# A change to a kernel

A Trainium2 kernel in raw Bass. Each change is traced through the code before it is run; then its result is given, and at the end why.

## The inputs

From the reference program:

~~~python
D_MODEL = 1024
BATCH = 1
SEQ = 1024
DEPTH = 1
DEC_BATCH = 8
DEC_SEQ = 1
PAST_LEN = 2048
PAGE_SIZE = 128
HEAD_DIM = 64
N_HEADS = D_MODEL // HEAD_DIM
N_KV_HEADS = 4
GROUP = N_HEADS // N_KV_HEADS
D_ATTN = N_HEADS * HEAD_DIM
D_KV = N_KV_HEADS * HEAD_DIM
D_RNN = D_MODEL
RNN_BLOCKS = 16
RNN_BLOCK = D_RNN // RNN_BLOCKS
RNN_CONV = 4
RG_C = 8.0
D_FF = ((8 * D_MODEL // 3 + 127) // 128) * 128
FFN_CONV = 3
META_TOKENS = 16
BLOCK = 128
EPS = 1e-6
SB_SCALE = 1.0 / math.sqrt(HEAD_DIM)
SB_BIAS_INIT = -8.0
D_IN = D_ATTN + 2 * D_KV + 2 * D_RNN + 2 * D_MODEL
SPLITS = (D_ATTN, D_ATTN + D_KV, D_ATTN + 2 * D_KV, D_ATTN + 2 * D_KV + D_RNN,
          D_ATTN + 2 * D_KV + 2 * D_RNN)
kernel_name = 'hybrid_stickbreak_rglru_convffn_step'
~~~

The reference program's inputs, by name, type and shape:

~~~text
x_prompt: float32 [1, 1024, 1024]
x_sample: float32 [8, 1, 1024]
cache_k: float32 [1, 160, 128, 4, 64]
cache_v: float32 [1, 160, 128, 4, 64]
page_table: int32 [8, 16]
state_rnn_h: float32 [1, 8, 1024]
state_rnn_conv: float32 [1, 8, 3, 1024]
state_ffn_conv: float32 [1, 8, 2, 5632]
meta_tokens: float32 [16, 1024]
g_mix: float32 [1, 1024]
w_in: float32 [1, 1024, 5632]
sb_bias: float32 [1, 16]
w_rnn_conv: float32 [1, 4, 1024]
b_rnn_conv: float32 [1, 1024]
w_rgate: float32 [1, 16, 64, 64]
b_rgate: float32 [1, 1024]
w_igate: float32 [1, 16, 64, 64]
b_igate: float32 [1, 1024]
rglru_lambda: float32 [1, 1024]
w_out: float32 [1, 1024, 1024]
g_ffn: float32 [1, 1024]
w_up: float32 [1, 1024, 5632]
w_ffn_conv: float32 [1, 3, 5632]
b_ffn_conv: float32 [1, 5632]
w_down: float32 [1, 2816, 1024]
g_final: float32 [1024]
~~~

## The kernel

This version passes the check below. Parts that the changes do not touch are left out, as marked.

~~~python
import concourse.bass as bass
from concourse import mybir
from contextlib import ExitStack
F32, F32R, BF16, I32 = mybir.dt.float32, mybir.dt.float32r, mybir.dt.bfloat16, mybir.dt.int32
ALU, ACT = mybir.AluOpType, mybir.ActivationFunctionType
P = 128
D = 1024
KT = D // P
SEQ, META, DEC = 1024, 16, 8
HD, HEADS, KVH = 64, 16, 4
PROMPT = META + SEQ
FIRST = DEC
LAST = DEC + PROMPT
# ... lines 14 to 23 left out
R_CONVSTATE, R_H0, R_CONVW, R_CONVB, R_BR, R_BI, R_LAM, R_GMIX, R_GFFN, N_ROWS = 0, 24, 32, 36, 37, 38, 39, 40, 41, 42
F_STATE, F_W, F_B, F_ROWS = 0, 16, 19, 20
# ... lines 26 to 29 left out
def nth(turn, per_turn, index, credit=0):
    return turn * per_turn + (index + 1 + credit)
class Chain:
    def __init__(self, eng, sem):
        self.eng, self.sem, self.base, self.n = eng, sem, 0, 0
    def turn(self, base, i, per_turn):
        self.base, self.n = base + i * per_turn, 0
    def mark(self, ins):
        ins.then_inc(self.sem, 1)
        self.n += 1
    def step(self, ins):
        self.mark(ins)
        self.eng.wait_ge(self.sem, self.base + self.n)
# ... lines 43 to 52 left out
def phase_qkv(nc, g, sem):
    ctx = ExitStack()
    with ctx:
        sb = lambda name, shape, dt=F32: ctx.enter_context(nc.sbuf_tensor(name, shape, dt))
# ... lines 57 to 91 left out
        proj_out = sem("a_proj_out")
# ... lines 93 to 99 left out
        act_step = sem("a_act_step")
# ... lines 101 to 104 left out
        with nc.Block() as block:
            @block.sync
            def _(sp):
# ... lines 108 to 143 left out
                for t in range(TILES):
                    sp.wait_ge(kv_out, t + 1)
                    done = kv_stored[t % 4]
# ... lines 147 to 157 left out
                    else:
                        sp.dma_start(g.v_scr[r:r + P, :], kv_tok[:, t % 4, 256:512]).then_inc(done, 16)
                def q_pair(i, last):
                    for s in range(2):
# ... lines 162 to 167 left out
                        for h in range(2):
                            sp.dma_start(g.q_scr[bass.ds(i * 4 + 2 * s + h, 1), :, :].rearrange("a p c -> p (a c)"),
                                         q_stage[HD * h:HD * (h + 1), s, FIRST:LAST]).then_inc(q_stored[s], 16)
# ... lines 171 to 181 left out
            def _(pool):
# ... lines 183 to 195 left out
                pool.memset(g.n_hi[:, :, LAST:COLS].bitcast(F32), 0.0).then_inc(consts, 1)
                pool.memset(g.n_lo[:, :, LAST:COLS].bitcast(F32), 0.0).then_inc(consts, 1)
                def low_part(slot, index):
                    pool.wait_ge(w_hi_ready, index)
                    pool.tensor_tensor(w_lo[:, slot, :, :], w_raw[:, slot, :, :],
                                       w_hi[:, slot, :, :].bitcast(F32), ALU.subtract).then_inc(w_lo_ready, 1)
# ... lines 202 to 205 left out
            def _(act):
                own = Chain(act, act_step)
                act.sem_inc(proj_out, 2)
# ... lines 209 to 219 left out
                def evacuate(bank, index, out, scale):
                    act.wait_ge(proj_done, index + 6)
                    act.activation(out, proj[:, bank, 0:CW], ACT.Copy, scale=scale).then_inc(proj_out, 1)
# ... lines 223 to 227 left out
                for t in range(TILES + 1):
                    if t < TILES:
                        _, nr = token_tile(t)
                        act.wait_ge(meaned, t + 1)
                        act.activation(stat[0:nr, 2, t:t + 1], stat[0:nr, 1, t:t + 1], ACT.Sqrt).then_inc(rooted, 1)
# ... lines 233 to 243 left out
                act.activation(lam[:, 0, :], g.par[:, :, R_LAM], ACT.Abs).then_inc(act_step, 1)
                kv_piece(1)
                act.wait_ge(act_step, 1)
                act.activation(lam[:, 1, :], lam[:, 0, :], ACT.Exp, scale=-1.0).then_inc(lam_exp, 1)
# ... lines 248 to 265 left out
            def _(dve):
                own = Chain(dve, dve_step)
                def mean(t):
                    _, nr = token_tile(t)
                    dve.wait_ge(squared, t + 1)
                    dve.tensor_scalar(stat[0:nr, 1, t:t + 1], stat[0:nr, 0, t:t + 1], 1.0 / D, EPS,
                                      ALU.mult, ALU.add).then_inc(meaned, 1)
                mean(0)
                for t in range(TILES + 2):
                    if t + 1 < TILES:
                        mean(t + 1)
                    if t < TILES:
# ... lines 278 to 280 left out
                        dve.tensor_scalar(x_tok[0:nr, t, :], x_tok[0:nr, t, :], stat[0:nr, 2, t:t + 1], None,
                                          ALU.mult).then_inc(normed, 1)
# ... lines 283 to 287 left out
                    if 1 <= t <= TILES:
# ... lines 289 to 293 left out
                        dve.tensor_tensor(tmp[:, u % 2, :, 0:nr], xt[:, u % 2, :, 0:nr],
                                          g.par[:, :, R_GMIX:R_GMIX + 1].to_broadcast([P, KT, nr]),
                                          ALU.mult).then_inc(scaled, 1)
                    if t >= 2:
# ... lines 298 to 300 left out
                        dve.tensor_tensor(g.n_lo[:, :, c0:c0 + nr], tmp[:, u % 2, :, 0:nr],
                                          g.n_hi[:, :, c0:c0 + nr].bitcast(F32), ALU.subtract).then_inc(lo_ready, 1)
                    if t in (5, 7):
                        n = (t - 5) // 2
                        dve.wait_ge(w_hi_ready, n + 1)
                        dve.tensor_tensor(w_lo[:, n, :, :], w_raw[:, n, :, :], w_hi[:, n, :, :].bitcast(F32),
                                          ALU.subtract).then_inc(w_lo_ready, 1)
# ... lines 308 to 332 left out
                def q_pair(i):
                    for s in range(2):
                        dve.wait_ge(proj_out, nth(i, 6, 12 + 3 * s + 2, 2))
# ... lines 336 to 351 left out
            def _(pe):
                pe.sem_inc(proj_done, 6)
                pe.wait_ge(consts, 3)
                def first_piece(p, k0, k1):
                    j, c = FIRST_PIECES[p]
                    if k0 == 0:
# ... lines 358 to 361 left out
                        pe.wait_ge(proj_out, p + 1)
# ... lines 363 to 387 left out
                def tile(slot, index, first_chunk, base):
                    pe.wait_ge(w_lo_ready, index + 2)
                    for c in range(CHUNKS):
                        n = first_chunk + c
                        pe.wait_ge(proj_out, base + n + 1)
# ... lines 393 to 397 left out
                pe.wait_ge(proj_out, 2 + 12)
# ... lines 399 to 409 left out
QB = 64
# ... lines 411 to 431 left out
def key_blocks(b):
    if b % 2:
        first = META + QB
        return [(m, first + P * (m - 1), P) for m in range(1, (b - 1) // 2 + 1)] + [(0, 0, first)]
# ... lines 436 to 464 left out
CHUNK_ORDER = [(w, c) for w in ("xr", "ga") for c in range(CHUNKS)] + \
    [("gr", 0), ("gr", 1), ("rg", 0), ("rg", 1), ("gr", 2), ("gb", 0), ("rg", 2), ("ig", 0), ("gb", 1), ("ig", 1),
     ("gb", 2), ("ig", 2)]
CHUNK_BANK = (0, 1, 0, 1, 0, 1, 0, 1, 0, 0, 1, 0, 1, 1, 0, 0, 1, 0)
CHUNK_BEFORE = (-1, -2, 0, 1, 2, 3, 4, 5, 6, 8, 7, 9, 10, 12, 11, 14, 13, 15)
CHUNK_NS = len(CHUNK_ORDER)
GATE_FIRST = CHUNK_ORDER.index(("rg", 0))
TILE_LAST = tuple(CHUNK_ORDER.index((w, CHUNKS - 1)) for w in ("xr", "ga", "gr"))
GATE_AT = {10: 8, 11: 9, 13: 12, 14: 13, 15: 15, 16: 17}
EARLY_OUT = {15: (14,)}
def spread():
    pieces = [(n, k) for n, (what, _) in enumerate(CHUNK_ORDER) if what not in ("rg", "ig") for k in range(KT)]
    places, at = [], 0
    for s in range(SLOTS):
        count = 6 if s < 8 or s % 3 == 0 else 5
        here, at = pieces[at:at + count], at + count
        place = []
        for n, k in here:
# ... lines 483 to 485 left out
                place.append((n, k, k + 1))
        places.append(place)
    assert at == len(pieces)
    return places
PLACES = spread()
# ... lines 491 to 502 stand in the diff
        self.g = g
# ... lines 504 to 511 stand in the diff
                self.g.mix[:, bass.ds(i + 1, 1), :].rearrange("p a c -> p (a c)"))
    def act_step(self, act, i, out, in_, func, after=None, **kw):
        if after is not None:
            act.wait_ge(self.tail_act, nth(i, TAIL, after))
# ... lines 516 to 546 stand in the diff
        here, ga = self.views(i)
# ... lines 548 to 576 stand in the diff
    ctx = ExitStack()
    with ctx:
        sb = lambda name, shape, dt=F32: ctx.enter_context(nc.sbuf_tensor(name, shape, dt))
        pb = lambda name, shape: ctx.enter_context(nc.psum_tensor(name, shape, F32))
        w_raw = g.w_raw
        w_hi = sb("b_w_hi", [P, 2, KT, P], F32R)
# ... lines 583 to 590 left out
        bias = sb("b_bias", [P, 1])
        ident_b = sb("b_ident_b", [P, P], BF16)
        w_t = sb("b_w_t", [P, 4, 4, P])
        xr, xc, gr, gb, rg, ig, pc, rc = (branch.xr, branch.xc, branch.gr, branch.gb, branch.rg, branch.ig,
                                          branch.pc, branch.rc)
# ... lines 596 to 626 left out
        proj_out = sem("b_proj_out")
# ... lines 628 to 637 left out
        av_out = sem("b_av_out")
# ... lines 639 to 650 left out
        xc_ready = sem("b_xc_ready")
        act_step = sem("b_act_step")
        dve_step = sem("b_dve_step")
# ... lines 654 to 656 left out
        with nc.Block() as block:
            @block.sync
            def _(sp):
                def load_w(slot, index, col):
                    sp.wait_ge(w_lo_ready, index)
                    sp.dma_start(w_raw[:, slot, :, :], w_view[:, :, bass.ds(col, P)]).then_inc(w_in[slot], 16)
# ... lines 663 to 704 left out
                def turn_loads(i, group, fresh, following):
# ... lines 706 to 712 left out
                    sp.wait_ge(proj_done, nth(i, CHUNK_NS, CHUNK_NS - 1))
# ... lines 714 to 759 left out
            def _(pool):
# ... lines 761 to 765 left out
                for n, (part, value) in enumerate(((gate_w[:, :, :], 0.0), (xc[:, LAST:COLS], 0.0), (zd_wide[:, :, :], 0.0), (spd[:, :, PAGES:PAGES + 1], 0.0))):
                    pool.wait_ge(inits, n + 2)
                    pool.memset(part, value).then_inc(inits, 1)
            @block.scalar
            def _(act):
                own = Chain(act, act_step)
                act.sem_inc(proj_out, 2)
# ... lines 773 to 782 left out
                high_part(0, CHUNK_NS, 16)
                act.preload_act_table_set("natural_log_exp_and_others")
                def score_out(i, s, first):
# ... lines 786 to 788 left out
                    if not first or s >= 2:
                        act.wait_ge(arg_ready, nth(i, SLOTS, s - 2, 1))
                    if not first or s > LAG:
                        act.wait_ge(wt_turned, nth(i, GROUPS, group_of(s - LAG, 0) - 1, GROUPS))
                    if b == 16:
                        act.activation(so[:, 1024:nk], p_z_last, ACT.Abs, bias=bias[:, 0:1])
                        act.activation(zs[:, 1024:nk], p_z_last, ACT.Identity, bias=bias[:, 0:1])
# ... lines 796 to 799 left out
                    own.mark(act.activation(so, pz, ACT.Abs, bias=bias[:, 0:1]))
                    act.activation(zs, pz, ACT.Identity, bias=bias[:, 0:1]).then_inc(z_copied, 1)
                def chunk_out(i, n, first):
                    what, c = CHUNK_ORDER[n]
                    cols = slice(CW * c, CW * (c + 1))
                    if what == "ga":
                        out = g.mix[:, bass.ds(i + 1, 1), cols].rearrange("p a c -> p (a c)")
# ... lines 807 to 815 stand in the diff
                    act.wait_ge(arg_ready, nth(i, SLOTS, s, 1))
                    act.activation(z[:, z_cols(s)], z[:, z_cols(s)], ACT.Exp).then_inc(w_ready, 1)
                def slots(i, first):
# ... lines 819 to 840 stand in the diff
                            own.step(act.activation(softd[:, :, :], softd[:, :, :], ACT.Exp, scale=-1.0))
                            act.activation(softd[:, :, :], softd[:, :, :], ACT.Ln, bias=1.0).then_inc(softd_done, 1)
                        for n in EARLY_OUT.get(s, ()):
                            chunk_out(i, n, first)
                        so = sums[:, soft_cols(s)]
                        act.wait_ge(act_step, own.base + own.n)
                        own.step(act.activation(so, so, ACT.Exp, scale=-1.0))
                        act.activation(so, so, ACT.Ln, bias=1.0).then_inc(soft_done, 1)
# ... lines 849 to 856 stand in the diff
                    assert own.n == 2 * SLOTS + 3
                slots(0, True)
                with act.Fori(1, KT, 1) as i:
                    slots(i, False)
                weights(KT, -2)
                weights(KT, -1)
                act.wait_ge(proj_out, nth(KT, CHUNK_NS, -1, 2))
                branch.act_gates(act, KT - 1)
            @block.vector
            def _(dve):
                own = Chain(dve, dve_step)
                for s, n in ((summed, 2), (arg_ready, 1), (wt_out, 2), (av_out, 1), (att_out, 1), (vd_copied, 1)):
# ... lines 869 to 874 stand in the diff
                def low_part(slot, index):
                    dve.wait_ge(w_hi_ready, index)
                    dve.tensor_tensor(w_lo[:, slot, :, :], w_raw[:, slot, :, :],
                                      w_hi[:, slot, :, :].bitcast(F32), ALU.subtract).then_inc(w_lo_ready, 1)
                low_part(0, 1)
                def turn_out(i, s, n):
                    b, q0, nq, nk = unit(s)
                    q = group_of(s, n)
                    here, rows = len(key_groups(b)[n]), min(nk, P)
                    dve.wait_ge(wt_turned, nth(i, GROUPS, q, GROUPS))
                    dve.wait_ge(av_group, nth(i, GROUPS, w_t_before(q), GROUPS))
                    dve.tensor_copy(w_t[0:rows, W_T_AT[q % GROUPS], 0:here, :],
                                    p_wt[0:rows, p_wt_at(q), 0:here, :]).then_inc(wt_out, 1)
                def values_out(i, s):
# ... lines 889 to 891 left out
                    dve.tensor_copy(g.mix[:, bass.ds(i if s >= 0 else i - 1, 1), FIRST + q0:FIRST + q0 + nq]
# ... lines 893 to 897 left out
                def summing(i, u):
# ... lines 899 to 901 left out
                    dve.tensor_tensor_scan(pos[:, ::-1], so[:, ::-1], pos[:, ::-1], 0.0, ALU.add, ALU.add)\
                       .then_inc(summed, 1)
                def argument(i, u):
                    dve.wait_ge(summed, nth(i, SLOTS, u, 2))
                    dve.tensor_tensor(z[:, z_cols(u)], z[:, z_cols(u)], sums[:, pos_cols(u)],
                                      ALU.subtract).then_inc(arg_ready, 1)
# ... lines 908 to 931 stand in the diff
                            own.step(ins)
                        else:
                            ins.then_inc(xc_ready, 1)
                CONV_STEPS = 8 + 2 + 2
                def decode(i, s):
                    if s == 11:
                        dve.wait_ge(softd_done, nth(i, 1, 0))
                        dve.tensor_tensor(spd[:, :, 0:PAGES], softd[:, :, :], posd[:, :, :],
                                          ALU.add).then_inc(posd_done, 1)
# ... lines 941 to 943 left out
                        dve.tensor_tensor_scan(flat(laterd)[:, 0:n - 1][:, ::-1],
                                               flat(g.page_mask)[:, 0:n - 1][:, ::-1],
                                               flat(spd)[:, 1:n][:, ::-1], 0.0,
                                               ALU.mult, ALU.add).then_inc(laterd_done, 1)
                    if s == 12:
                        dve.wait_ge(td_done, nth(i, 1, 0))
                        dve.tensor_tensor(zd, zd, p_td, ALU.subtract).then_inc(argd_ready, 1)
                def decode_scores_out(i):
                    dve.wait_ge(zd_done, nth(i, 8, 7))
                    dve.tensor_tensor(zd, p_zd, g.bias_all[:, :].unsqueeze(2).to_broadcast([P, HEADS, PAGES]),
                                      ALU.add).then_inc(zd_read, 1)
# ... lines 955 to 959 left out
                def decode_values_out(i):
                    dve.wait_ge(vd_picked, nth(i, 1, -1))
                    dve.sem_inc(passed, 1)
                    for odd in range(2):
                        rows = slice(HD * odd, HD * (odd + 1))
                        last = dve.tensor_copy(g.att_dec[rows, :, bass.ds(i - 1, 1)], p_pick[rows, :].unsqueeze(2))
                    last.then_inc(att_out, 1)
                def slots(i, first):
                    if first:
                        own.turn(0, 0, 0)
                    else:
                        own.turn(-TAIL_STEPS - LATE_STEPS, i, CONV_STEPS + TAIL_STEPS + LATE_STEPS)
                    for s in range(SLOTS):
                        u, v = s - 1, s - LAG
                        groups = len(key_groups(unit(v)[0])) if v >= 0 or not first else 0
                        if v >= 1 or not first:
# ... lines 976 to 982 stand in the diff
                            decode_scores_out(i)
                        if u >= 0 or not first:
                            positive(i, u)
                            summing(i, u)
                        for n in range(min(groups, 2)):
                            turn_out(i, v, n)
                        if u >= 0 or not first:
                            argument(i, u)
                        for n in range(2, groups):
                            turn_out(i, v, n)
                        if s in W_AT:
# ... lines 994 to 999 stand in the diff
                                branch.late(dve, own, i - 1, part)
                        conv(i, s)
                    assert own.n == CONV_STEPS + (0 if first else TAIL_STEPS + LATE_STEPS), own.n
                slots(0, True)
                with dve.Fori(1, KT, 1) as i:
                    slots(i, False)
                own.turn(-TAIL_STEPS - LATE_STEPS, KT, CONV_STEPS + TAIL_STEPS + LATE_STEPS)
                for s in range(LAG + 1):
                    values_out(KT, s - LAG - 1)
                    if s == 1:
                        decode_sum_out(KT)
                    if s == 0:
                        positive(KT, -1)
                        summing(KT, -1)
                        argument(KT, -1)
# ... lines 1015 to 1021 stand in the diff
                own.step(dve.tensor_tensor(g.mix[:, 0:KT - 1, 0:DEC], g.mix[:, 0:KT - 1, 0:DEC],
                                           g.gate_dec[:, 0:KT - 1, :], ALU.add))
            @block.tensor
            def _(pe):
                for s, n in ((proj_done, CHUNK_NS), (qk_done, SLOTS), (wt_turned, GROUPS), (av_group, GROUPS),
                             (page_used, 2)):
# ... lines 1028 to 1030 left out
                def scores(i, s):
# ... lines 1032 to 1035 left out
                    pe.wait_ge(q_arr[Q_AT[s]], 32 * nth(i, len(users), users.index(s)))
# ... lines 1037 to 1135 left out
                def project_piece(i, n, k0, k1):
                    what, c = CHUNK_ORDER[n]
                    if k0 == 0:
                        pe.wait_ge(proj_out, nth(i, CHUNK_NS, CHUNK_BEFORE[n], 2))
                    if what in ("rg", "ig"):
                        if n == GATE_FIRST:
                            pe.wait_ge(xc_ready, nth(i, 1, 0))
# ... lines 1143 to 1146 left out
                        tile = ("xr", "ga", "gr", "gb").index(what)
# ... lines 1148 to 1184 left out
def phase_out(nc, g, branch, sem):
    ctx = ExitStack()
    with ctx:
        sb = lambda name, shape, dt=F32: ctx.enter_context(nc.sbuf_tensor(name, shape, dt))
# ... lines 1189 to 1193 left out
        xn = branch.gr[:, 0:D]
        tmp = branch.rg[:, 0:D].rearrange("p (k c) -> p k c", c=P)
# ... lines 1196 to 1212 left out
        with nc.Block() as block:
            @block.sync
            def _(sp):
                def load_x(t):
# ... lines 1217 to 1219 left out
                    if t < 2:
                        sp.wait_ge(branch.tail_done, KT)
# ... lines 1222 to 1244 left out
            def _(pool):
                for k in range(KT):
                    pool.wait_ge(wo_hi_ready, k + 1)
                    pool.tensor_tensor(wo_lo[:, k, :], wo_raw[:, k % 2, :], wo_hi[:, k, :].bitcast(F32),
                                       ALU.subtract).then_inc(wo_lo_ready, 1)
            @block.scalar
            def _(act):
                def mix_high(k):
                    if k == KT - 1:
                        act.wait_ge(branch.tail_done, KT)
                        act.wait_ge(dec_added, 1)
                    act.activation(g.n_hi[:, k, 0:LAST], g.mix[:, k, 0:LAST], ACT.Copy, scale=0.5).then_inc(mix_hi, 1)
                for k in range(KT):
                    if k == 1:
                        mix_high(0)
                        mix_high(1)
# ... lines 1261 to 1272 stand in the diff
                    c0, nr = token_tile(t)
                    act.wait_ge(added, t + 1)
                    if t:
                        act.wait_ge(squared, t)
                    act.activation(p_junk[0:nr, :], x1[t % 2][0:nr, :], ACT.Square,
                                   accum_out=stat[0:nr, 0, t:t + 1]).then_inc(squared, 1)
                    act.wait_ge(meaned, t + 1)
                    act.activation(stat[0:nr, 2, t:t + 1], stat[0:nr, 1, t:t + 1], ACT.Sqrt).then_inc(rooted, 1)
                    act.wait_ge(scaled, t + 1)
                    r0 = 0 if t else FDEC
                    act.activation(g.n_hi[:, :, c0 + r0:c0 + nr], tmp[:, :, r0:nr], ACT.Copy).then_inc(hi_ready, 1)
            @block.vector
# ... lines 1285 to 1292 stand in the diff
                    dve.wait_ge(mix_hi, k + 1)
                    dve.scalar_tensor_tensor(g.n_lo[:, k, 0:LAST], g.mix[:, k, 0:LAST], 0.5,
                                             g.n_hi[:, k, 0:LAST].bitcast(F32), ALU.mult,
                                             ALU.subtract).then_inc(mix_lo, 1)
                dve.wait_ge(branch.tail_done, KT)
                for t in range(TILES):
# ... lines 1299 to 1301 left out
                    dve.tensor_tensor(x1[t % 2][0:nr, :], p_x1[0:nr, t % 2, :], x1[t % 2][0:nr, :],
                                      ALU.add).then_inc(added, 1)
                    dve.wait_ge(squared, t + 1)
                    dve.tensor_scalar(stat[0:nr, 1, t:t + 1], stat[0:nr, 0, t:t + 1], 1.0 / D, EPS,
                                      ALU.mult, ALU.add).then_inc(meaned, 1)
# ... lines 1307 to 1311 left out
                    dve.tensor_scalar(xn[0:nr, :], x1[t % 2][0:nr, :], stat[0:nr, 2, t:t + 1], None,
                                      ALU.mult).then_inc(normed, 1)
# ... lines 1314 to 1317 left out
                    for to, src, n in ((0, 0, nr),) if t else ((FDEC, 0, DEC), (FTOK, FTOK, nr - FTOK)):
                        last = dve.tensor_tensor(tmp[:, :, to:to + n], p_xt[:, :, src:src + n],
                                                 g.par[:, :, R_GFFN:R_GFFN + 1].to_broadcast([P, KT, n]), ALU.mult)
                    last.then_inc(scaled, 1)
                    dve.wait_ge(hi_ready, t + 1)
                    dve.tensor_tensor(g.n_lo[:, :, c0 + r0:c0 + nr], tmp[:, :, r0:nr],
                                      g.n_hi[:, :, c0 + r0:c0 + nr].bitcast(F32), ALU.subtract).then_inc(lo_ready, 1)
# ... lines 1325 to 1364 left out
def phase_ffn(nc, g, sem):
    ctx = ExitStack()
    with ctx:
        sb = lambda name, shape, dt=F32: ctx.enter_context(nc.sbuf_tensor(name, shape, dt))
# ... lines 1369 to 1407 left out
        with nc.Block() as block:
            @block.sync
            def _(sp):
                def load_up(slot, index, i, u):
                    sp.wait_ge(lo_ready, index)
                    sp.dma_start(w_raw[:, slot, :, :], up_view[:, :, bass.ds(up_col(i, u), P)]).then_inc(w_arr[slot], 16)
                def load_down(slot, index, i, n):
                    sp.wait_ge(lo_ready, index)
                    sp.dma_start(w_raw[:, slot, :, :].rearrange("p k c -> p (k c)"),
                                 g.w_down[0, bass.ds(i * (FPAIR * P) + P * n, P), :]).then_inc(w_arr[slot], 16)
# ... lines 1418 to 1436 left out
            def _(pool):
                pool.sem_inc(lo_ready, 2)
                def low_up(slot, index, raw):
                    pool.wait_ge(hi_up, index)
                    pool.tensor_tensor(w_lo[:, slot, :, :], w_raw[:, raw, :, :],
                                       w_hi[:, slot, :, :].bitcast(F32), ALU.subtract).then_inc(lo_ready, 1)
                def low_down(n, index, raw):
                    pool.wait_ge(hi_down, index)
                    pool.tensor_tensor(wd_lo[:, n, :], w_raw[:, raw, :, :].rearrange("p k c -> p (k c)"),
                                       wd_hi[:, n, :].bitcast(F32), ALU.subtract).then_inc(lo_ready, 1)
# ... lines 1447 to 1457 left out
                for n in range(2):
                    pool.wait_ge(hi_down, 2 * TURNS - 1 + n)
                    pool.tensor_tensor(w_lo[:, n, :, :], w_raw[:, 1 - n, :, :], w_hi[:, n, :, :].bitcast(F32),
                                       ALU.subtract).then_inc(lo_ready, 1)
            @block.scalar
            def _(act):
# ... lines 1464 to 1481 left out
                def gelu(i, n):
                    act.wait_ge(conv_done, nth(i, 4, 2 * n, 2))
                    act.activation(cv[:, 0, FDEC:LAST], cv[:, 0, FDEC:LAST], ACT.Gelu_apprx_tanh).then_inc(gelu_done, 1)
                def high_a(m, n):
                    act.wait_ge(prod_done, nth(m, FPAIR, n, 2))
                    act.activation(a_hi[:, n, FDEC:LAST], prod[:, n, FDEC:LAST], ACT.Copy).then_inc(a_hi_ready, 1)
# ... lines 1488 to 1527 left out
            def _(dve):
# ... lines 1529 to 1532 left out
                def conv(i, u):
# ... lines 1534 to 1536 left out
                    par = fpar[:, bass.ds(tile, 1), :].rearrange("p a r -> p (a r)")
                    own.step(dve.tensor_copy(fp[:, :], par))
                    cw = lambda j: fp[:, F_W + j:F_W + j + 1]
                    cb = fp[:, F_B:F_B + 1]
                    here = g.u_out[:, bass.ds(tile, 1), :].rearrange("p a r -> p (a r)")
# ... lines 1542 to 1550 left out
                    dve.scalar_tensor_tensor(c[:, FTOK:LAST], x[:, FTOK - 2:LAST - 2], cw(0),
                                             c[:, FTOK:LAST], ALU.mult, ALU.add).then_inc(conv_done, 1)
                def gated(i, n):
                    dve.wait_ge(gelu_done, nth(i, FPAIR, n))
                    dve.wait_ge(conv_done, nth(i, 4, 2 * n + 1, 2))
                    dve.tensor_tensor(prod[:, n, FDEC:LAST], cv[:, 0, FDEC:LAST], cv[:, 1, FDEC:LAST],
                                      ALU.mult).then_inc(prod_done, 1)
                    dve.wait_ge(prod_done, nth(i, FPAIR, n, 2))
                def low_a(m):
                    for n in range(FPAIR):
                        dve.wait_ge(a_hi_ready, nth(m, FPAIR, n))
                        dve.tensor_tensor(a_lo[:, n, FDEC:LAST], prod[:, n, FDEC:LAST], a_hi[:, n, FDEC:LAST].bitcast(F32),
                                          ALU.subtract).then_inc(a_lo_ready, 1)
                    dve.wait_ge(a_lo_ready, nth(m, FPAIR, 1, 1))
                def add_down(m, chunks):
                    for n in chunks:
# ... lines 1567 to 1569 left out
                        dve.tensor_tensor(to, to, p_down[:, n % 4, 0:FW], ALU.add).then_inc(down_out, 1)
# ... lines 1571 to 1641 left out
def phase_last(nc, g, sem):
    ctx = ExitStack()
    with ctx:
        sb = lambda name, shape, dt=F32: ctx.enter_context(nc.sbuf_tensor(name, shape, dt))
# ... lines 1646 to 1666 left out
        with nc.Block() as block:
# ... lines 1668 to 1741 left out
            def _(pe):
                for t in range(TILES):
# ... lines 1744 to 1750 left out
                    for n in kept_after(t):
                        src, first, to = kept[n]
# ... lines 1753 to 1768 left out
def hybrid_step(nc, a, o):
    ctx = ExitStack()
    with ctx:
        sb = lambda name, shape, dt=F32: ctx.enter_context(nc.sbuf_tensor(name, shape, dt))
        sem = lambda name: ctx.enter_context(nc.semaphore(name))
# ... lines 1774 to 1776 left out
        g.mix = sb("mix", [P, KT + 1, COLS])
# ... lines 1778 to 1781 left out
        g.par = sb("par", [P, KT, N_ROWS])
        g.rates = sb("rates", [P, 4, KT])
# ... lines 1784 to 1790 left out
        g.h_out = sb("h_out", [P, KT, DEC + 1])
        g.att_dec = sb("att_dec", [P, KT, DEC])
        g.gate_dec = sb("gate_dec", [P, KT, DEC])
# ... lines 1794 to 1801 left out
        with ExitStack() as branch_ctx:
            branch = Branch(nc, branch_ctx, g, sem)
# ... lines 1804 to 1818 left out
def kernel(**inputs):
# ... lines 1820 to 1824 left out
    for name in _INS:
        x = np.ascontiguousarray(inputs[name])
        arrays[f"in_{name}"] = x
        ins[name] = nc.dram_tensor(f"in_{name}", x.shape, mybir.dt.from_np(x.dtype), kind="ExternalInput").ap()
# ... lines 1829 to 1833 left out
~~~

## The check

Each version is built for the chip and then run in the instruction-level simulator with its race detector on. The run must end, and the outputs must be finite and agree with the reference within bounds. A version can fail by a data race, a semaphore race, a deadlock, NaN or inf, wrong values, a read of memory that it has not written, or a refusal by the build. The simulator fills memory that was never written with NaN and refuses most reads of bytes that still belong to an earlier tile. The race detector takes semaphore waits and drains, with what follows from them, as order. Queue order serves between TensorE's matmuls and transposes, except in the row-tile case below; on another engine it does not order a compute instruction's write after an earlier compute instruction's read, whatever the distance. It also counts as data races, when nothing orders them, two engines on one PSUM bank and 32-partition quadrant, reads included; two matmuls from different row tiles of one tiling mode into one bank and quadrant; and two Pool instructions in which different Q7 cores both read or both write the same 16 partitions, the cores being counted from each operand's start partition. A wait on an engine's compute instruction covers its earlier compute instructions. Most reads of SBUF or PSUM bytes last written under another tensor's name are refused, padding included.

## Change 1, to the kernel above

~~~diff
--- before.py
+++ after.py
@@ -491,12 +491,15 @@
 W_AT = (1, 4, 8, 13)
 V_STEPS = {14: (0, 1), 15: (2, 3), 16: (4, 5), 17: (6, 7)}
 PAGES_AT = {**{s + 1: (s + 2,) for s in range(8)}, 14: (10, 11), 15: (12, 13)}
-LATE_AT = {1: (0,), 3: (1,), 4: (2,), 5: (3,), 6: (4,)}
+ACT_LATE_AT = {0: 0, 1: 1, 2: 2, 5: 3}
+LATE_AT = {1: (0,), 3: (1,), 4: (2,), 6: (3,), 8: (4,), 10: (5, 6)}
 def chunks_of(s):
     return [n for n, _, k1 in PLACES[s] if k1 == KT] + ([GATE_AT[s]] if s in GATE_AT else [])
 assert [n for s in range(SLOTS) for n in chunks_of(s)] == list(range(CHUNK_NS))
-T_GR, T_GA, T_GB, T_R, T_I, T_Y, T_SQRT, T_LN, T_A, T_RS, TAIL = range(11)
-TAIL_STEPS, LATE_STEPS = 1, 10
+T_GR, T_GB, T_R, T_GA, T_I, T_Y, T_A, T_LN2, T_LN, T_ROOT, TAIL = range(11)
+S_IN, S_LOG, S_ROOT, S_STATE, STAGES = range(5)
+TAIL_STEPS, LATE_STEPS = 1, 7
+TINY = 1e-18
 class Branch:
     def __init__(self, nc, ctx, g, sem):
         sb = lambda name, shape: ctx.enter_context(nc.sbuf_tensor(name, shape, F32))
@@ -504,8 +507,8 @@
         self.xr, self.xc, self.gr, self.gb, self.rg, self.ig = (
             sb(f"r_{name}", [P, COLS]) for name in ("xr", "xc", "gr", "gb", "rg", "ig"))
         self.pc = sb("r_pc", [P, N_ROWS])
-        self.rc = sb("r_rc", [P, 4])
-        self.gated, self.root_used, self.tail_done = sem("r_gated"), sem("r_root_used"), sem("r_tail_done")
+        self.rc = sb("r_rc", [P, 5])
+        self.gated, self.stage, self.tail_done = sem("r_gated"), sem("r_stage"), sem("r_tail_done")
         self.tail_act = sem("r_tail_act")
     def views(self, i):
         return (self.g.mix[:, bass.ds(i, 1), :].rearrange("p a c -> p (a c)"),
@@ -516,31 +519,34 @@
         act.activation(out, in_, func, **kw).then_inc(self.tail_act, 1)
     def act_gates(self, act, i):
         _, ga = self.views(i)
-        gr, gb, rg = self.gr, self.gb, self.rg
+        gr, gb, rg, ig, rc = self.gr, self.gb, self.rg, self.ig, self.rc
         self.act_step(act, i, gr[:, :], gr[:, :], ACT.Gelu_apprx_tanh)
+        self.act_step(act, i, gb[:, :], gb[:, :], ACT.Tanh, scale=0.5)
+        self.act_step(act, i, rg[:, :], rg[:, :], ACT.Tanh, bias=rc[:, 2:3], scale=0.5)
         self.act_step(act, i, ga, ga, ACT.Tanh, scale=0.5)
-        self.act_step(act, i, gb[:, :], gb[:, :], ACT.Tanh, scale=0.5)
-        self.act_step(act, i, rg[:, :], rg[:, :], ACT.Tanh, bias=self.rc[:, 2:3], scale=0.5)
-    def act_rate(self, act, i):
-        gr, rg, ig, rc = self.gr, self.rg, self.ig, self.rc
         self.act_step(act, i, ig[:, :], ig[:, :], ACT.Tanh, bias=rc[:, 3:4], scale=0.5)
         act.wait_ge(self.gated, nth(i, 1, 0))
         self.act_step(act, i, gr[:, :], rg[:, :], ACT.Tanh, T_R, bias=rc[:, 1:2], scale=rc[:, 1:2])
-    def act_roots(self, act, i):
-        gr = self.gr
-        self.act_step(act, i, self.xr[:, :], gr[:, :], ACT.Sqrt, T_Y, scale=2.0)
         act.preload_act_table_set("natural_log_exp_and_others")
-        self.act_step(act, i, gr[:, :], gr[:, :], ACT.Ln, T_SQRT, bias=1.0)
-    def act_late(self, act, i, s):
-        if s == 0:
-            self.act_step(act, i, self.rg[:, :], self.rg[:, :], ACT.Exp, bias=self.rc[:, 0:1], scale=self.rc[:, 0:1])
-        if s == 1:
-            self.act_step(act, i, self.gr[:, :], self.gr[:, :], ACT.Exp, T_LN, scale=-0.5)
-    def gate(self, dve, own, i):
-        _, ga = self.views(i)
+    def act_late(self, act, i, part):
+        xc, gr, rg, rc = self.xc, self.gr, self.rg, self.rc
+        if part == 0:
+            self.act_step(act, i, rg[:, :], rg[:, :], ACT.Exp, bias=rc[:, 0:1], scale=rc[:, 0:1])
+        if part == 1:
+            act.wait_ge(self.stage, nth(i, STAGES, S_IN))
+            self.act_step(act, i, xc[:, 0:LAST], gr[:, 0:LAST], ACT.Ln, T_Y, bias=rc[:, 4:5], scale=2.0)
+        if part == 2:
+            self.act_step(act, i, gr[:, 0:LAST], gr[:, 0:LAST], ACT.Ln, T_LN2, bias=1.0)
+        if part == 3:
+            act.wait_ge(self.stage, nth(i, STAGES, S_LOG))
+            self.act_step(act, i, gr[:, 0:LAST], gr[:, 0:LAST], ACT.Exp, scale=0.5)
+    def gate(self, dve, i):
         dve.wait_ge(self.tail_act, nth(i, TAIL, T_GB))
         dve.scalar_tensor_tensor(self.gb[:, :], self.gb[:, :], 1.0, self.gr[:, :], ALU.add,
                                  ALU.mult).then_inc(self.gated, 1)
+    def gate_dec(self, dve, own, i):
+        _, ga = self.views(i)
+        dve.wait_ge(self.tail_act, nth(i, TAIL, T_GA))
         own.step(dve.tensor_scalar(self.g.gate_dec[:, bass.ds(i, 1), :].rearrange("p a c -> p (a c)"),
                                    ga[:, 0:DEC], 1.0, None, ALU.add))
     def late(self, dve, own, i, part):
@@ -548,29 +554,34 @@
         g, xr, xc, gr, gb, rg, ig = self.g, self.xr, self.xc, self.gr, self.gb, self.rg, self.ig
         if part == 0:
             dve.wait_ge(self.tail_act, nth(i, TAIL, T_I))
-            own.step(dve.scalar_tensor_tensor(ig[:, :], ig[:, :], 1.0, xc[:, :], ALU.add, ALU.mult))
-            dve.wait_ge(self.tail_act, nth(i, TAIL, T_SQRT))
-            dve.scalar_tensor_tensor(ig[:, :], ig[:, :], 0.5, xr[:, :], ALU.mult, ALU.mult)\
-               .then_inc(self.root_used, 1)
+            dve.scalar_tensor_tensor(ig[:, :], ig[:, :], 1.0, xc[:, :], ALU.add, ALU.mult).then_inc(self.stage, 1)
         if part == 1:
-            own.mark(dve.scalar_tensor_tensor(here[:, FIRST:LAST], ga[:, FIRST:LAST], 1.0,
+            own.step(dve.scalar_tensor_tensor(here[:, FIRST:LAST], ga[:, FIRST:LAST], 1.0,
                                               here[:, FIRST:LAST], ALU.add, ALU.mult))
-            dve.wait_ge(self.root_used, nth(i, 1, 0))
-            dve.wait_ge(self.tail_act, nth(i, TAIL, T_RS))
-            own.step(dve.tensor_tensor(ig[:, :], ig[:, :], gr[:, :], ALU.mult))
         if part == 2:
+            dve.wait_ge(self.tail_act, nth(i, TAIL, T_LN))
+            dve.tensor_tensor(gr[:, 0:LAST], xc[:, 0:LAST], gr[:, 0:LAST], ALU.subtract).then_inc(self.stage, 1)
+        if part == 3:
+            dve.wait_ge(self.tail_act, nth(i, TAIL, T_ROOT))
+            dve.wait_ge(self.stage, nth(i, STAGES, S_LOG))
+            dve.scalar_tensor_tensor(ig[:, 0:LAST], ig[:, 0:LAST], 0.5, gr[:, 0:LAST], ALU.mult, ALU.mult)\
+               .then_inc(self.stage, 1)
+        if part == 4:
+            dve.wait_ge(self.stage, nth(i, STAGES, S_ROOT))
             own.mark(dve.tensor_tensor_scan(ig[:, FIRST:LAST], rg[:, FIRST:LAST], ig[:, FIRST:LAST], 0.0,
                                             ALU.mult, ALU.add))
-            own.step(dve.tensor_tensor(rg[:, 0:DEC], rg[:, 0:DEC], self.pc[:, R_H0:R_H0 + DEC], ALU.mult))
+            own.step(dve.tensor_tensor(rg[:, 0:DEC], rg[:, 0:DEC],
+                                       g.par[:, bass.ds(i, 1), R_H0:R_H0 + DEC].rearrange("p a r -> p (a r)"),
+                                       ALU.mult))
             own.step(dve.tensor_tensor(ig[:, 0:DEC], ig[:, 0:DEC], rg[:, 0:DEC], ALU.add))
             own.mark(dve.tensor_copy(g.h_out[:, bass.ds(i, 1), 0:DEC].rearrange("p a c -> p (a c)"),
                                      ig[:, 0:DEC]))
-            own.step(dve.tensor_copy(g.h_out[:, bass.ds(i, 1), DEC:DEC + 1].rearrange("p a c -> p (a c)"),
-                                     ig[:, LAST - 1:LAST]))
-        if part == 3:
+            dve.tensor_copy(g.h_out[:, bass.ds(i, 1), DEC:DEC + 1].rearrange("p a c -> p (a c)"),
+                            ig[:, LAST - 1:LAST]).then_inc(self.stage, 1)
+        if part == 5:
             own.step(dve.tensor_tensor(gb[:, 0:LAST], gb[:, 0:LAST], ig[:, 0:LAST], ALU.mult))
             own.step(dve.tensor_copy(here[:, 0:DEC], gb[:, 0:DEC]))
-        if part == 4:
+        if part == 6:
             dve.tensor_tensor(here[:, FIRST:LAST], gb[:, FIRST:LAST], here[:, FIRST:LAST],
                               ALU.add).then_inc(self.tail_done, 1)
 def phase_mix(nc, g, branch, sem):
@@ -807,9 +818,13 @@
                     else:
                         out = {"xr": xr, "gr": gr, "gb": gb, "rg": rg, "ig": ig}[what][:, cols]
                     if n == 0 and not first:
-                        act.wait_ge(branch.root_used, nth(i, 1, 0) - 1)
-                    if n == 6 and not first:
-                        act.wait_ge(branch.tail_done, nth(i, 1, 0) - 1)
+                        act.wait_ge(xc_ready, nth(i, 1, 0) - 1)
+                    if what in ("gr", "rg", "gb") and c == 0 and not first:
+                        done = {"gr": S_ROOT, "rg": S_STATE}
+                        if what in done:
+                            act.wait_ge(branch.stage, nth(i - 1, STAGES, done[what]))
+                        else:
+                            act.wait_ge(branch.tail_done, nth(i, 1, 0) - 1)
                     act.wait_ge(proj_done, nth(i, CHUNK_NS, n, CHUNK_NS))
                     act.activation(out, p_proj[:, CHUNK_BANK[n], 0:CW], ACT.Copy).then_inc(proj_out, 1)
                 def weights(i, s):
@@ -819,22 +834,21 @@
                     own.turn(0, i, 2 * SLOTS + 3)
                     own.step(act.activation(bias[:, 0:1], g.bias_pair[:, bass.ds(i, 1)], ACT.Copy))
                     for s in range(SLOTS):
+                        if s == 0 and not first:
+                            weights(i, -2)
+                            act.wait_ge(proj_out, nth(i, CHUNK_NS, -1, 2))
+                            branch.act_gates(act, i - 1)
                         score_out(i, s, first)
                         if 2 <= s <= 9:
                             act.wait_ge(page_used, nth(i, 16, s - 2, 2))
                             act.activation(k_t[:, :, :].rearrange("p a c -> p (a c)"), p_kt[:, :],
                                            ACT.Copy).then_inc(kt_out, 1)
-                        if not first or s >= 2:
+                        if s >= 2 or s == 1 and not first:
                             weights(i, s - 2)
                         if s in W_AT:
                             t = W_AT.index(s)
                             high_part((t + 1) % 2, nth(i, CHUNK_NS, CHUNK_NS - 1) if t == 0
                                       else nth(i, CHUNK_NS, TILE_LAST[t - 1], CHUNK_NS), 16 * (nth(i, 2, (0, 1, 1, 2)[t])))
-                        if s == 0 and not first:
-                            act.wait_ge(proj_out, nth(i, CHUNK_NS, -1, 2))
-                            branch.act_gates(act, i - 1)
-                            branch.act_rate(act, i - 1)
-                            branch.act_roots(act, i - 1)
                         if s == 11:
                             act.wait_ge(zd_read, nth(i, 1, 0))
                             own.step(act.activation(softd[:, :, :], zd[:, :, :], ACT.Abs))
@@ -849,8 +863,8 @@
                         for n in chunks_of(s):
                             if n not in EARLY_OUT.get(s, ()):
                                 chunk_out(i, n, first)
-                        if not first:
-                            branch.act_late(act, i - 1, s)
+                        if not first and s in ACT_LATE_AT:
+                            branch.act_late(act, i - 1, ACT_LATE_AT[s])
                         if s == 13:
                             act.wait_ge(argd_ready, nth(i, 1, 0))
                             act.activation(zd[:, :, :], zd[:, :, :], ACT.Exp).then_inc(wd_ready, 1)
@@ -869,6 +883,7 @@
                     dve.sem_inc(s, n)
                 dve.wait_ge(inits, 6)
                 dve.wait_ge(masks, 3)
+                dve.memset(rc[:, 4:5], TINY)
                 for n in range(4):
                     dve.tensor_copy(pick[32 * n:32 * (n + 1), :],
                                     g.ident[32 * n:32 * (n + 1), 32 * n:32 * n + HEADS]).then_inc(masks, 1)
@@ -908,24 +923,24 @@
                 def conv(i, s):
                     cw = lambda j: pc[:, R_CONVW + j:R_CONVW + j + 1]
                     cb = pc[:, R_CONVB:R_CONVB + 1]
-                    if s == 4:
+                    if s == 5:
                         own.mark(dve.tensor_copy(pc[:, :], g.par[:, bass.ds(i, 1), :].rearrange("p a r -> p (a r)")))
-                        own.mark(dve.tensor_copy(rc[:, :], g.rates[:, :, bass.ds(i, 1)].rearrange("p r a -> p (r a)")))
+                        own.mark(dve.tensor_copy(rc[:, 0:4], g.rates[:, :, bass.ds(i, 1)].rearrange("p r a -> p (r a)")))
                         dve.wait_ge(proj_out, nth(i, CHUNK_NS, 2, 2))
                         own.mark(dve.tensor_copy(g.x_out[:, bass.ds(i, 1), 0:DEC].rearrange("p a c -> p (a c)"),
                                                  xr[:, 0:DEC]))
                         own.step(dve.tensor_copy(g.x_out[:, bass.ds(i, 1), DEC:DEC + 3].rearrange("p a c -> p (a c)"),
                                                  xr[:, LAST - 3:LAST]))
                         own.step(dve.tensor_scalar(xc[:, 0:DEC], xr[:, 0:DEC], cw(3), cb, ALU.mult, ALU.add))
+                        own.step(dve.memset(xr[:, FIRST - 3:FIRST], 0.0))
+                        own.step(dve.tensor_scalar(xc[:, FIRST:LAST], xr[:, FIRST:LAST], cw(3), cb,
+                                                   ALU.mult, ALU.add))
+                    if s == 6:
                         for j in range(3):
                             own.step(dve.scalar_tensor_tensor(xc[:, 0:DEC], pc[:, R_CONVSTATE + j:R_CONVSTATE + 24:3],
                                                               cw(j), xc[:, 0:DEC], ALU.mult, ALU.add))
-                    if s == 6:
-                        own.step(dve.memset(xr[:, FIRST - 3:FIRST], 0.0))
-                        own.step(dve.tensor_scalar(xc[:, FIRST:LAST], xr[:, FIRST:LAST], cw(3), cb,
-                                                   ALU.mult, ALU.add))
-                    if s in (7, 8, 9):
-                        j = 9 - s
+                    if s in (6, 7, 9):
+                        j = (6, 7, 9)[::-1].index(s)
                         ins = dve.scalar_tensor_tensor(xc[:, FIRST:LAST], xr[:, FIRST - 3 + j:LAST - 3 + j], cw(j),
                                                        xc[:, FIRST:LAST], ALU.mult, ALU.add)
                         if j:
@@ -976,7 +991,6 @@
                             values_out(i, v - 1)
                         if s == 1 and not first:
                             decode_sum_out(i)
-                            branch.gate(dve, own, i - 1)
                         if s == 4 and not first:
                             decode_values_out(i)
                         if s == 10:
@@ -994,6 +1008,10 @@
                             low_part((W_AT.index(s) + 1) % 2, nth(i, 4, W_AT.index(s) + 1))
                         decode(i, s)
                         if not first:
+                            if s == 0:
+                                branch.gate(dve, i - 1)
+                            if s == 1:
+                                branch.gate_dec(dve, own, i - 1)
                             if s == LAG:
                                 dve.wait_ge(av_out, nth(i, SLOTS, -1, 1))
                             for part in LATE_AT.get(s, ()):
@@ -1015,7 +1033,8 @@
                     for n in range(len(key_groups(unit(s - LAG)[0])) if s < LAG else 0):
                         turn_out(KT, s - LAG, n)
                 decode_values_out(KT)
-                branch.gate(dve, own, KT - 1)
+                branch.gate(dve, KT - 1)
+                branch.gate_dec(dve, own, KT - 1)
                 dve.wait_ge(att_out, KT + 1)
                 own.step(dve.tensor_tensor(g.gate_dec[:, :, :], g.gate_dec[:, :, :], g.att_dec[:, :, :], ALU.mult))
                 dve.wait_ge(branch.tail_done, KT - 1)
@@ -1261,12 +1280,10 @@
                     act.wait_ge(w_arr[k % 2], 16 * (k // 2 + 1))
                     act.activation(wo_hi[:, k, :], wo_raw[:, k % 2, :], ACT.Copy).then_inc(wo_hi_ready, 1)
                     if k == 1:
-                        branch.act_rate(act, KT - 1)
+                        for part in range(3):
+                            branch.act_late(act, KT - 1, part)
                     if k == 2:
-                        branch.act_roots(act, KT - 1)
-                    if k == 3:
-                        for s in range(2):
-                            branch.act_late(act, KT - 1, s)
+                        branch.act_late(act, KT - 1, 3)
                     if 1 <= k < KT - 1:
                         mix_high(k + 1)
                 for t in range(TILES):
@@ -1285,8 +1302,8 @@
             def _(dve):
                 own = Chain(dve, dve_step)
                 for k in range(KT):
-                    if 1 <= k <= 5:
-                        branch.late(dve, own, KT - 1, k - 1)
+                    for part in ((), (0,), (1, 2), (3,), (4,), (5, 6), (), ())[k]:
+                        branch.late(dve, own, KT - 1, part)
                     if k == 5:
                         dve.tensor_tensor(g.mix[:, KT - 1, 0:DEC], g.mix[:, KT - 1, 0:DEC],
                                           g.gate_dec[:, KT - 1, :], ALU.add).then_inc(dec_added, 1)
~~~

### Trace

1. Diff inventory.
- Constants: LATE_AT has 7 parts, ACT_LATE_AT has 4; tail_act order is renumbered (TAIL 10), STAGES=4, LATE_STEPS=7.
- Branch: `rc` grows to 5 columns; semaphore `root_used` becomes `stage`.
- act_gates, act_late, gate, gate_dec, late: sqrt(2y)/sqrt(1+y) becomes exp(0.5(ln(2y+TINY)-ln(1+y))), using `xc` and `gr`.
- chunk_out: new guards on xr, gr, rg, gb.
- ACT slots: weights(-2) and the gates move ahead of score_out(0).
- DVE: memset of rc[:,4:5]; conv is regrouped; gate at s=0, gate_dec at s=1.
- Tail and phase_out: late parts are redistributed.

2. tail_act numbering. act_gates issues gr 0, gb 1, rg 2, ga 3, ig 4, y 5. act_late issues rg Exp 6, xc Ln 7, gr Ln 8, gr Exp 9. These match T_GR, T_GB, T_R, T_GA, T_I, T_Y, T_A, T_LN2, T_LN, T_ROOT. Ten per turn equals TAIL.

3. stage numbering. Parts 0, 2, 3, 4 each increment once, in the order S_IN, S_LOG, S_ROOT, S_STATE. Tile 0 gives 1 to 4 and tile 7 gives 29 to 32. All increments are on DVE, so no different increment can meet a wait.

4. Own counts on DVE. conv: s=5 has 3 marks and 4 steps (7), s=6 has 3+1, s=7 has 1; total 12 = CONV_STEPS, and s=9 feeds xc_ready. `(6, 7, 9)[::-1].index(s)` gives j=2,1,0. Late: part 1 one, part 4 four, part 5 two, total 7. gate_dec adds 1. The base for i=1 is -8+20=12, and for KT it is 152 = 12+7*20. The assert holds.

5. Value. With y=tanh(x) and a²=exp(-2x), 1-a²=2y/(1+y). Part 2 subtracts ln(1+y) in `gr` from ln(2y) in `xc`; Exp at scale 0.5 gives the root. y=0 gives ln(1e-18), which is finite. Part 3 multiplies by 0.5, which completes the input sigmoid. The values agree.

6. Is rc[:,4:5] written and ordered before the ACT bias read? `dve.memset(rc[:, 4:5], TINY)` has no increment, but act_late part 1 waits S_IN, a later DVE instruction, and that covers it. The per-turn copy now touches only rc[:,0:4]. g.rates has four rows, so the shapes match.

7. Does that copy at conv s=5 overtake ACT reads of the previous tile's rates? The last such reader is part 0 (number 6). DVE part 2 at s=4 waits T_LN (number 8) first. Closed. `pc` is overwritten too, but h0 now comes from g.par.

8. xc as scratch. ACT writes xc[:,0:LAST] after S_IN, so DVE's part 0 read is done. PE's gate matmuls on xc ended before the last chunk evacuation, which waits proj_done. Padding LAST:COLS keeps the Pool zero. DVE part 2 reads xc at s=4 and conv rewrites it at s=5. Queue order does not serve there, yet the x_out `own.step` before the first xc write waits on a later DVE instruction, covering the read.

9. xr. The square root no longer lives there. chunk 0 of turn i waits xc_ready >= i, signalled by conv j=0, the last reader of xr. At i=1 that is 1. In conv, memset xr[5:8] follows the stepped read of xr[0:8].

10. gr, rg, gb, ig before evacuation. `PLACES` and `GATE_AT` put chunk 6 at slot 9, chunk 8 at slot 10, chunk 11 at slot 13, chunk 13 at slot 14.

11. ACT on itself: y reads rg, then part 0 writes rg in place with no `after`. Is the write ordered after the read? In slot 0, score_out marks act_step later than y, and `act.wait_ge(act_step, own.base + own.n)` precedes part 0. This covers y. For tile 7 the two lie in different Blocks. The boundary code is not printed, but ACT also passes the S_IN wait only after part 0, so that wait does not help. In phase_out, mix_high(k) for k=0,1 waits nothing shown.

12. Continuing step 11: the end of phase_mix's Block has to order many other cross-block reuses (phase_out reads mix without its producers' waits). Mix rows 0 and 1 are read by mix_high at once, so the blocks are evidently separated. The Trainium skill does not say what a Block's end does; a drain orders the rg read.

13. ga in mix[i]. gate_dec waits T_GA. Part 1 at s=3 follows part 0's T_I wait and is now `own.step`, so its read of ga is complete before values_out overwrites that row. The av_out wait at s==LAG still precedes part 1 if LAG is 3; the line is left out, though part 1 keeps its old slot.

14. Deadlock in slot 0. ACT: weights(-2) needs argument(-2) from DVE slot 16 of the previous turn. Gates then block on `gated`. DVE reaches gate at the end of s=0 after argument(-1), whose soft_done came in the previous turn, and turn_out(-3), whose w_ready was also given earlier. Neither needs score_out(0). gate waits T_GB, issued before ACT's gated wait. No cycle on printed lines; PE's slot order is partly left out.

15. Later cross waits. ACT s=1 end needs DVE s=1 end: that needs soft of slot 0, high_part at s=1 (earlier on ACT) and turning of slot -2 (w_ready given). ACT s=5 needs DVE s=4, which needs T_LN from ACT s=2. weights(-1) runs at s=1. All run forward.

16. Tail. ACT does both weights, then the gates; DVE reaches gate(KT-1), then gate_dec with T_GA issued before the gated wait. Phase_out: ACT k=1 does mix_high(0),(1), then parts 0 to 2; DVE needs mix_hi 1 for k=0 and gives S_IN at k=1. ACT k=2 part 3 needs S_LOG from DVE k=2, which needs mix_hi 2 only. tail_done 8 comes at DVE k=5, before mix_high(7). Closed.

17. DVE inside late: part 3 waits S_LOG, covering part 0's ig; part 4 waits S_ROOT; the h_out copy of LAST-1 follows steps that cover the scan. Part 5 follows steps covering gate's gb. The gr Tanh overwrite waits `gated`, after DVE read gelu.

18. Weighing. Counts, waits and values all agree. The riskiest new access is the use of xc as logarithm scratch between two convolutions; S_IN closes its start and the x_out `own.step` closes its end. Leftover doubt lies in omitted PE lines and in the aliases of phase_out. The forecast is a pass.

Verdict before the run: it passes the check (chance of passing: 85 in 100).

### Result

The version passed the check. It also gave the right result on a Trainium2 chip.

## Why change 1 passed

A near version failed with a data race:

~~~text
RaceCondition: Single-core race (core 0)
WRITE(mix) without proper synchronization with prior op READ(mix) which is DVE instruction #241, but this WRITE is only synchronized with DVE instructions through #239.
Prior Instruction I-5439 : DVE TensorScalarPtr out=[dt.float32@mix_set:R[DVE_tmp_5437][[9450, 128], [1, 1040]]] in=[dt.float32@mix_set:R[DVE_tmp_5444][[9450, 128], [1, 1040]], 1, dt.float32@mix_set:R[DVE_tmp_5437][[9450, 128], [1, 1040]]] op0=AluOpType.add reverse0=False op1=AluOpType.mult reverse1=False apply_transpose=False is_tensor_scalar_addr=False is_scalar_tensor_tensor=True is_tensor_tensor_scan=False negate_second_output=False  update:S[b_dve_step]++1
[cut]
~~~

From that version to this one:

~~~diff
--- before.py
+++ after.py
@@ -557,5 +557,5 @@
             dve.scalar_tensor_tensor(ig[:, :], ig[:, :], 1.0, xc[:, :], ALU.add, ALU.mult).then_inc(self.stage, 1)
         if part == 1:
-            own.mark(dve.scalar_tensor_tensor(here[:, FIRST:LAST], ga[:, FIRST:LAST], 1.0,
+            own.step(dve.scalar_tensor_tensor(here[:, FIRST:LAST], ga[:, FIRST:LAST], 1.0,
                                               here[:, FIRST:LAST], ALU.add, ALU.mult))
         if part == 2:
~~~

The easiest place to break is the row `ga` of tile i-1, which is `g.mix` row i. Part 1 of `late` reads it at slot 3 of turn i. For units of the current turn, `values_out` later writes `g.mix[:, bass.ds(i if s >= 0 else i - 1, 1), ...]`, the same row, also on DVE. The check's stated rule is that queue order on DVE does not order a write after an earlier read.

Before the change, part 1 ended in the `own.step` on the `ig`/`gr` product, whose wait covered the marked read. The change removes that product, so part 1 must wait for itself: `own.step(dve.scalar_tensor_tensor(here[:, FIRST:LAST], ga[:, FIRST:LAST], ...`.

The near version had `own.mark` there. Its message names that instruction as the unordered reader: `op0=AluOpType.add`, `op1=AluOpType.mult`, two `mix` inputs and `update:S[b_dve_step]++1`, as DVE #241, with the write ordered only through #239. The message does not print the writer; `values_out` is the likely one. Part 2's wait on `tail_act` at slot 4 did not cover the read. With `step`, DVE waits for the count that the reader itself raises, so every later DVE write is ordered after it.

The trace in hindsight. The forecast was right. Step 13 decided it: it names part 1 as "now `own.step`" and ties that to the `values_out` overwrite.

Step 16 is false in one word: S_LOG at DVE k=2 "needs mix_hi 2 only". Part 2 also waits `tail_act` for T_LN of tile 7, which is 7*10 + 8 + 1 = 79. ACT issues that at k=1, so the absence of a cycle stands.

Step 12 rested on a guess about the Block boundary, step 13 on the unprinted LAG, and step 14 partly on unprinted PE order. The pass settles that the version as a whole runs without a reported race or deadlock; it does not show what orders the `rg` rewrite of tile 7.

To carry over. When a change removes the last stepped instruction of a DVE group, check whether a merely marked read before it loses its only wait ahead of a later DVE write to the same row.
